# A change to a kernel

A Trainium2 kernel in raw Bass. Each change is traced through the code before it is run; then its result is given, and at the end why.

## The inputs

From the reference program:

~~~python
D_MODEL = 1024
BATCH = 1
SEQ = 1024
DEPTH = 1
D_MIX = D_MODEL
D_CONV = D_MIX // 2
CONV_GROUPS = 8
D_GLA = D_MIX - D_CONV
GLA_HEADS = 4
HEAD_V = D_GLA // GLA_HEADS
HEAD_K = HEAD_V // 2
D_GLA_K = GLA_HEADS * HEAD_K
GATE_RANK = 16
GATE_NORMALIZER = 16.0
CHUNK = 64
D_FF = 2816
CONV_WIDTH = 3
EPS = 1e-6
SPLIT_SIZES = (D_CONV, D_CONV, D_CONV,
               D_GLA_K, D_GLA_K, D_GLA, D_GLA,
               GATE_RANK, GATE_RANK)
D_IN = sum(SPLIT_SIZES)
N_MIXERS = 2
RMS_EPS = 1e-6
MLA_HEADS = 8
QK_NOPE_DIM = 128
QK_ROPE_DIM = 64
V_HEAD_DIM = 128
Q_LORA_RANK = 384
KV_LORA_RANK = 256
ROPE_THETA = 10000.0
Q_BLOCK = 128
MLA_WIDTH = MLA_HEADS * V_HEAD_DIM
MLA_QK_DIM = QK_NOPE_DIM + QK_ROPE_DIM
MLA_IN_WIDTH = Q_LORA_RANK + KV_LORA_RANK + QK_ROPE_DIM + MLA_WIDTH
HYENA_WIDTH = D_MODEL
HYENA_ORDER = 2
SHORT_CONV = 3
POS_EMB_DIM = 33
POS_BANDS = (POS_EMB_DIM - 1) // 2
FILTER_HIDDEN = 64
N_DIRS = 2
DECAY_TARGET = 1e-2
FAST_DECAY_PCT = 0.3
def setup_inputs(seed=0):
    out = dict(first_inputs(seed))
    for name, value in second_inputs(seed + 1).items():
        if name != "x":
            out[name + "_2"] = value
    return out
def setup_inputs(seed=0):
    import zlib
    import numpy as np
    out = dict(_drawn_inputs(seed))
    spreads = {}
    factors = {'gate_bias_fwd': 4.613,
     'gate_bias_bwd': 4.299,
     'l0_norm_2': 8.0,
     'l0_q_norm_2': 8.0,
     'l0_kv_norm_2': 8.0,
     'final_norm_2': 5.9}
    for name, (base, spread) in spreads.items():
        noise = np.random.default_rng([zlib.crc32(name.encode()), seed]).standard_normal(out[name].shape)
        drawn = base * np.exp(spread * noise) if base else spread * noise
        out[name] = jnp.asarray(drawn.astype(out[name].dtype))
    for name, factor in factors.items():
        out[name] = (out[name] * factor).astype(out[name].dtype)
    return out
~~~

## The kernel

This version passes the check below. Parts that the changes do not touch are left out, as marked.

~~~python
from contextlib import ExitStack
import concourse.bass as bass
from concourse import mybir
ACT = mybir.ActivationFunctionType
ALU = mybir.AluOpType
AX = mybir.AxisListType
F32 = mybir.dt.float32
F32R = mybir.dt.float32r
U8 = mybir.dt.uint8
P = 128
T = 1024
HT = 512
D = 1024
KT = D // P
TT = T // P
FF = 2816
FT = FF // P
HEADS = 4
CH = 64
NCH = T // CH
DMA = 16
EPS = 1e-6
MH = 8
ROPE = 64
QR, KVR = 384, 256
QT, KVT = QR // P, KVR // P
CT = QT + KVT
SOFT = (P + ROPE) ** -0.5
RING = 3
STG = 2
# ... lines 31 to 37 stand in the diff
U_L0 = U_DOWN + 2 * FT
U_ATT = U_L0 + 14
U_LAST = U_ATT + 12
NU = U_LAST + 8
DEEP = 5
BY_ACT = (*range(U_OUT + 2, U_L0 + 5),)
KINDS = ("P1", "P2", "P6", "P5", "P7", "P4", "P3")
SW_ORDER = [(q + back, kind) for q in range(SP, FT + 1)
            for back, kind in ((0, "P1"), (-1, "P4"), (0, "P2"), (-1, "P3"), (0, "P6"), (0, "P5"), (0, "P7"))
            if SP <= q + back < FT]
SW_TAKEN = [(q + back, part) for q in range(SP, FT + 1) for back, part in ((-1, "C22"), (-1, "C12"), (0, "C11"))
            if SP <= q + back < FT]
SW_MADE = ("T1", "T3", "B11", "B21", "T4", "T2", "B22")
SW_RIGHT = {"P1": "B11", "P2": "B21", "P3": "B22", "P4": "T4", "P5": "T1", "P6": "T2", "P7": "T3"}
L0_SLOTS = (0, 1, 2, 3, 0, 1, 2, 3, 0, 1, 2, 3, 0, 1)
E_CONV = U_CONV
E_OUT = U_OUT
E_L0 = E_OUT + 2 * KT
E_LAST = E_L0 + 14
GLA_AT = {0: "scores0", 2: "scores1", 4: "keys", 6: "values", 10: "sums", 21: "output", 23: "norm"}
C_PRE, C_POST, C_FPRE, C_FPOST, C_L0, C_FIN = (KT * n for n in range(6))
C_CN = 6 * KT
C_HN = C_CN + CT
C_BIAS = C_HN + 1
C_CA = C_BIAS + HEADS
C_CF = C_CA + 12
NC = C_CF + 6 * FT
LINE_PAD = 88
def block_kernel(nc, xT, w_units, cols, w_gate, cos_t, sin_t, ident_t, mask_t, outT):
    ctx = ExitStack()
    with ctx:
        def sem(name):
            return ctx.enter_context(nc.semaphore(name))
        def sb(name, shape, dt=F32):
            return ctx.enter_context(nc.sbuf_tensor(name, shape, dt))
        def over(*tensors):
            with ExitStack() as s:
                return [s.enter_context(nc.sbuf_tensor(*t)) for t in tensors]
        mix = nc.dram_tensor("mix", (12 * P, T), F32, kind="Internal").ap()
        resid1 = nc.dram_tensor("resid1", (KT, P, T), F32, kind="Internal").ap()
        resid2 = nc.dram_tensor("resid2", (KT, P, T), F32, kind="Internal").ap()
        acts = nc.dram_tensor("acts", (FT, P, T), F32, kind="Internal").ap()
        gates = nc.dram_tensor("gates", (MH, P, T), F32, kind="Internal").ap()
        heads = nc.dram_tensor("heads", (MH, P, T), F32, kind="Internal").ap()
        col = sb("col", [P, NC])
        idn = sb("idn", [P, P])
        ones = sb("ones", [P, P])
        epsc = sb("epsc", [P, 2])
        mask = sb("mask", [P, 2, HT], U8)
        stat = sb("stat", [P, 4, 4])
        dec = sb("dec", [P, 2, NCH])
        sb("to_line", [P, LINE_PAD])
        wstage = sb("wstage", [P, STG, 8, P])
        wh = sb("wh", [P, RING, 8, P], F32R)
        wl = sb("wl", [P, RING, 8, P], F32R)
        rstd = sb("rstd", [P, T])
        root = sb("root", [P, T])
        sq = sb("sq", [P, 2, T])
        xin, = over(("xin", [P, KT, T], F32))
        ko, vt, ki, kq, gc, qi, conv, prod = over(
            ("ko", [P, T], F32), ("vt", [P, T], F32), ("ki", [P, T], F32), ("kq", [P, T], F32),
            ("gc", [P, T], F32), ("qi", [P, T], F32), ("conv", [P, T], F32), ("prod", [P, T], F32))
        yo, = over(("yo", [P, KT, T], F32))
        yoh, = over(("yoh", [P, KT, T], F32R))
        _f, sw3 = over(("pad12", [P, 6, T], F32), ("sw3", [P, 8, P], F32R))
        ch, gspill = over(("ch", [P, CT, T], F32R), ("gspill", [P, 3, T], F32))
        _c, qnh, qnl, qps = over(("pad2", [P, CT, T], F32), ("qnh", [P, 2, HT], F32R),
                                 ("qnl", [P, 2, HT], F32R), ("qps", [P, 2, HT], F32R))
        sb("region1", [P, 8 * T])
        hh, hl = over(("hh", [P, KT, T], F32R), ("hl", [P, KT, T], F32R))
        hhf, hlf = over(("hhf", [P, KT, T], F32), ("hlf", [P, KT, T], F32))
        ybh, ybl = over(("ybh", [P, 4, T], F32R), ("ybl", [P, 4, T], F32R))
        _e, wy = over(("pad9", [P, 8, T], F32), ("wy", [P, 8, 8, P], F32R))
        pth, ptl, vh, vl, pp = over(
            ("pth", [P, TT, HT], F32R), ("ptl", [P, TT, HT], F32R), ("vh", [P, TT, 2 * P], F32R),
            ("vl", [P, TT, 2 * P], F32R), ("pp", [P, 4, T], F32))
        y3, res = over(("y3", [P, KT, T], F32), ("res", [P, KT, T], F32))
        sb("region2", [P, 16 * T])
        yah, yal, cum, m01, lr, wg = over(
            ("yah", [P, 4, T], F32R), ("yal", [P, 4, T], F32R), ("cum", [P, HEADS, T], F32),
            ("m01", [P, T], F32), ("lr", [32, T], F32), ("wg", [32, HEADS, P], F32))
        spill, _y, sgo, _z, spv, scf, scb = over(
            ("spill", [P, 3, T], F32), ("pad3", [P, 4, T], F32), ("sgo", [P, T], F32), ("pad4", [P, HEADS, T], F32),
            ("spv", [P, NCH, P], F32), ("scf", [P, HT], F32), ("scb", [P, HT], F32))
        _w, xr = over(("pad5", [P, 12, T], F32), ("xr", [P, 2, T], F32))
        uu, t3h, t3l, t4l, t1h, t1l, cc = over(
            ("uu", [P, 2, T], F32), ("t3h", [P, 4, HT], F32R), ("t3l", [P, 4, HT], F32R), ("t4l", [P, 4, HT], F32R),
            ("t1h", [P, 4, HT], F32R), ("t1l", [P, 4, HT], F32R), ("cc", [P, 3, T], F32))
        _g, t3f, t4f, _h, t1f = over(("pad13", [P, 4, T], F32), ("t3f", [P, 4, HT], F32), ("t4f", [P, 4, HT], F32),
                                     ("pad14", [P, 2, T], F32), ("t1f", [P, 4, HT], F32))
        _x, wx = over(("pad8", [P, 8, T], F32), ("wx", [P, 4, 8, P], F32R))
        kph, kpl, cost, sint, cl, cq, acc = over(
            ("kph", [P, T], F32R), ("kpl", [P, T], F32R), ("cost", [P, T], F32), ("sint", [P, T], F32),
            ("cl", [P, CT, T], F32R), ("cq", [P, CT, T], F32), ("acc", [P, T], F32))
        _a, _b, knh, knl, rope, qpb = over(
            ("pad6", [P, 4, T], F32), ("pad7", [P, CT, T], F32), ("knh", [P, 2, T], F32R),
            ("knl", [P, 2, T], F32R), ("rope", [P, 2, HT], F32), ("qpb", [P, 2, HT], F32R))
        sb("region3", [P, 15 * T])
        psum = ctx.enter_context(nc.psum_tensor("psum", [P, 8, HT], F32))
        kot, vv, sc = ko, vt, sq[:, 1, :]
        def bank(n):
            return psum[:, n, :]
        def slot(n):
            return psum[:, 2 * n:2 * n + 2, :].rearrange("p a b -> p (a b)")
        def in_slot(n):
            return wh[:, n], wl[:, n]
        EXTRA = ((wx[:, 0], wx[:, 1]), (wx[:, 2], wx[:, 3]))
        DEEP_PLACES = (EXTRA[0], EXTRA[1], in_slot(1), in_slot(2), in_slot(0))
        OUT_PLACES = (in_slot(1), in_slot(2), in_slot(0), *((wy[:, 2 * j], wy[:, 2 * j + 1]) for j in range(4)),
                      in_slot(1), in_slot(2), in_slot(0), EXTRA[0], EXTRA[1], in_slot(1), in_slot(2), in_slot(0),
                      EXTRA[0], EXTRA[1], in_slot(1), in_slot(2), in_slot(0), EXTRA[0])
        def half_slot(n, part):
            return tuple(w[:, n % RING, 4 * part:4 * part + 4] for w in (wh, wl))
        SW_PLACES = {"P1": half_slot(2 * SP - 1, 0), "P2": half_slot(2 * SP - 1, 1),
                     "P6": half_slot(2 * SP, 0), "P5": half_slot(2 * SP, 1),
                     "P7": half_slot(2 * SP + 1, 0), "P4": half_slot(2 * SP + 1, 1), "P3": (sw3[:, 0:4], sw3[:, 4:8])}
        T0, T1 = slice(0, HT), slice(HT, T)
        SW_HIGH = {"B11": hh[:, 0:4, T0], "B21": hh[:, 4:8, T0], "B22": hh[:, 4:8, T1], "T2": hh[:, 0:4, T1],
                   "T1": t1h[:, :, :], "T3": t3h[:, :, :], "T4": yoh[:, 0:4, T0]}
        SW_LOW = {"B11": hl[:, 0:4, T0], "B21": hl[:, 4:8, T0], "B22": hl[:, 4:8, T1], "T2": hl[:, 0:4, T1],
                  "T1": t1l[:, :, :], "T3": t3l[:, :, :], "T4": t4l[:, :, :]}
        SW_FULL = {"B11": yo[:, 0:4, T0], "B21": yo[:, 4:8, T0], "B22": yo[:, 4:8, T1], "T2": yo[:, 0:4, T1],
                   "T1": t1f[:, :, :], "T3": t3f[:, :, :], "T4": t4f[:, :, :]}
        sums_of = {kind: sq[:, n // 2, n % 2 * HT:n % 2 * HT + HT].rearrange("p (k m) -> p k m", k=4)
                   for n, kind in enumerate(("P5", "P6", "P7", "P3"))}
        a_tiles = [(hh, hhf, k) for k in range(4)] + [(hl, hlf, k) for k in range(4)] \
            + [(hh, hhf, k) for k in range(4, 8)] + [(hl, hlf, k) for k in range(4, 7)]
        ain = [f[:, k, T1] for _w, f, k in a_tiles[0::3]]
        ah = [r[:, k, T1] for r, _f, k in a_tiles[1::3]]
        al = [r[:, k, T1] for r, _f, k in a_tiles[2::3]]
        def product_unit(q, kind):
            return U_SW + 7 * (q - SP) + KINDS.index(kind)
        def product_done(q, kind):
            return U_SW + SW_ORDER.index((q, kind)) + 1
        def taken_after(q, part):
            return 2 * SP + SW_TAKEN.index((q, part)) + 1
        def snapped_after(q, n):
            return 3 * (q - SP) + n + 1
        def snap_place(q, n):
            return (root[:, T0], (root[:, T1], rstd[:, T0])[(q - SP) % 2], rstd[:, T1])[n]
        def made(name, piece):
            return 2 * SW_MADE.index(name) + piece + 1
        def loads(u):
            return u if u < U_SW else u - 5 * NS
        def stage(u):
            return wstage[:, loads(u) % STG]
        def staged(u):
            return w_loaded[loads(u) % STG], DMA * (loads(u) // STG + 1)
        def pair_stage(q, s):
            return wstage[:, (U_SW + s) % STG]
        def pair_staged(q, s):
            n = U_SW + 2 * (q - SP) + s
            return w_loaded[n % STG], DMA * (n // STG + 1)
        def product_source(q, kind):
            if kind in sums_of:
                return sums_of[kind]
            return pair_stage(q, kind == "P4")[:, 4 * (kind != "P1"):4 * (kind != "P1") + 4]
        def ring(u):
            return (u + 1) % RING
        def place(u):
            if u < U_OUT:
                return in_slot(u % RING)
            if u < U_FF + 5:
                return OUT_PLACES[u - U_OUT]
            if u < U_SW:
                return in_slot((u - U_FF + 2) % RING)
            if u < U_DOWN:
                return SW_PLACES[KINDS[(u - U_SW) % 7]]
            if u < U_L0 + 4:
                return DEEP_PLACES[(u - U_DOWN) % DEEP]
            return in_slot(ring(u))
        def place_free(u):
            if u < RING:
                return None
            if U_OUT + 3 <= u < U_OUT + 7:
                return U_OUT
            if u == U_OUT + 7:
                return U_OUT + 1
            if u in (U_OUT + 8, U_OUT + 9):
                return u - 6
            if u in (U_OUT + 10, U_OUT + 11):
                return U_OUT + 1
            if U_OUT + 12 <= u < U_FF + 5:
                return u - DEEP + 1
            if U_FF + 5 <= u < U_FF + 8:
                return u - 3
            if U_SW <= u < U_DOWN:
                q, kind = SP + (u - U_SW) // 7, KINDS[(u - U_SW) % 7]
                if q > SP:
# ... lines 227 to 233 stand in the diff
                return U_L0 + (3 if u == U_L0 + 5 else 4)
            return u - RING + 1
        def dram_unit(u):
            return u if u < U_OUT + KT else u - KT if u < U_SW else u - KT - 5 * NS - (FT if u >= U_DOWN + FT else 0)
        def halves_before(n, half):
            return 2 * KT * (n - 1) + KT * half
        def head_parts(k):
            if k < CT:
                return ch[:, k, :], cl[:, k, :]
            if k < CT + 2:
                return knh[:, k - CT, :], knl[:, k - CT, :]
            return kph[:, :], kpl[:, :]
        def chunk_kv(c):
            q = c // 2
            return bank(4 + 2 * (c % 2) + q // 4)[:, q % 4 * P:q % 4 * P + P]
        w_loaded = [sem(f"w_loaded{i}") for i in range(STG)]
        w_high, w_split, w_act = sem("w_high"), sem("w_split"), sem("w_act")
        unit_done = sem("unit_done")
        col_in, const_in, tile_in = sem("col_in"), sem("const_in"), [sem(f"tile_in{k}") for k in range(KT)]
        ones_set, m01_set, pad_set = sem("ones_set"), sem("m01_set"), sem("pad_set")
        mask_set = sem("mask_set")
        h_hi, h_lo, sq_ready, sq_used = sem("h_hi"), sem("h_lo"), sem("sq_ready"), sem("sq_used")
        root_ready, rstd_ready, evac = sem("root_ready"), sem("rstd_ready"), sem("evac")
        go_silu, spilled = sem("go_silu"), [sem(f"spilled{j}") for j in range(3)]
        gate_done, gate_fn, la_ready, cum_ready = sem("gate_done"), sem("gate_fn"), sem("la_ready"), sem("cum_ready")
        prod_ready, conv_mid, conv_sum = sem("prod_ready"), sem("conv_mid"), sem("conv_sum")
        ya_hi, ya_lo = sem("ya_hi"), sem("ya_lo")
        q_in, k_in, v_in, g_in = sem("q_in"), sem("k_in"), sem("v_in"), [sem("g_in0"), sem("g_in1")]
        gate_evac = sem("gate_evac")
        exp_q, exp_k, to_last, exp_last = sem("exp_q"), sem("exp_k"), sem("to_last"), sem("exp_last")
        qi_ready, ki_ready, to_first = sem("qi_ready"), sem("ki_ready"), sem("to_first")
        kout_ready = sem("kout_ready")
        kt_done, vt_done, kot_ready, vv_ready = sem("kt_done"), sem("vt_done"), sem("kot_ready"), sem("vv_ready")
        kv_done, state_step, sc_done, sc_masked = sem("kv_done"), sem("state_step"), sem("sc_done"), sem("sc_masked")
        sc_ready, o_done, osq_ready, osum_done = sem("sc_ready"), sem("o_done"), sem("osq_ready"), sem("osum_done")
        oroot, o_norm, yb_hi, yb_lo = sem("oroot"), sem("o_norm"), sem("yb_hi"), sem("yb_lo")
        yb_last = sem("yb_last")
        acc_step, half_sum, half_root, half_rstd = sem("acc_step"), sem("half_sum"), sem("half_root"), sem("half_rstd")
        half_tile, norm_sum = sem("half_tile"), sem("norm_sum")
        xr_in = [[sem(f"xr_in{k}{half}") for half in range(2)] for k in range(2)]
        res_scaled, res_ready, res_out = sem("res_scaled"), sem("res_ready"), sem("res_out")
        sw_sum, sw_hi, sw_lo, sw_snap = sem("sw_sum"), sem("sw_hi"), sem("sw_lo"), sem("sw_snap")
        w_sum, val_taken, halves_done = sem("w_sum"), sem("val_taken"), sem("halves_done")
        up_evac, tap_sum, act_silu, a_mul = sem("up_evac"), sem("tap_sum"), sem("act_silu"), sem("a_mul")
        act_out = [sem(f"act_out{j}") for j in range(2)]
        a_hi, a_lo, down_done = sem("a_hi"), sem("a_lo"), sem("down_done")
        y_even, y_odd = sem("y_even"), sem("y_odd")
        rope_in, rope_part, kp_sum, kp_hi, kp_lo = sem("rope_in"), sem("rope_part"), sem("kp_sum"), sem("kp_hi"), sem("kp_lo")
        csq_ready, cacc_step, csum_done, c_root, c_rstd = sem("csq_ready"), sem("cacc_step"), sem("csum_done"), sem("c_root"), sem("c_rstd")
        c_norm, c_hi, c_lo = sem("c_norm"), sem("c_hi"), sem("c_lo")
        gate_silu, gate_out = sem("gate_silu"), [sem(f"gate_out{j}") for j in range(3)]
        piece_done, piece_hi, piece_out = sem("piece_done"), sem("piece_hi"), sem("piece_out")
        qp_part, qp_sum, qp_hi, qp_lo = sem("qp_part"), sem("qp_sum"), sem("qp_hi"), sem("qp_lo")
        s_done, s_max, s_bias, s_exp = sem("s_done"), sem("s_max"), sem("s_bias"), sem("s_exp")
        s_inv, p_ready, t_done, pt_hi, pt_lo = sem("s_inv"), sem("p_ready"), sem("t_done"), sem("pt_hi"), sem("pt_lo")
        pv_done, og_ready = sem("pv_done"), sem("og_ready")
        gate_in, head_out = [sem(f"gate_in{g}") for g in range(2)], [sem(f"head_out{g}") for g in range(2)]
        o_in, oh_ready, ol_ready = [sem("o_in0"), sem("o_in1")], sem("oh_ready"), sem("ol_ready")
        half_done, y_scaled = sem("half_done"), sem("y_scaled")
        def residual_in(m):
            return tile_in[m], DMA * (2 + sum(i % DEEP == m for i in range(2 * FT)))
        fin_half, out_half = sem("fin_half"), sem("out_half")
        fsq_ready, facc_step, fin_ready, out_done = sem("fsq_ready"), sem("facc_step"), sem("fin_ready"), sem("out_done")
        block = ctx.enter_context(nc.Block())
        def wait(eng, s, v):
            if not isinstance(v, int) or v > 0:
                eng.wait_ge(s, v)
        PIECES = (
            ((1, 0, "N1", 6), (2, 0, "R1", 7), (2, 1, "V0", 7), (3, 0, "V1", 6), (3, 1, "K0", 7), (4, 0, "V2", 6),
             (4, 1, "K1", 7), (5, 0, "V3", 6), (5, 1, "N0", 7)),
            ((1, 0, "N1", 6), (3, 0, "K0", 6), (4, 0, "K1", 7), (5, 0, "N0", 6), (6, 0, "R0", 7)))
        AHEAD = ("K0", "K1", "N0", "R0")
        FIRST = ("R0", "N0", "K0", "K1")
        PAIR = len(PIECES[0]) + len(PIECES[1])
        def pieces(pair, par, step, place, last):
            base, found = pair * PAIR + (len(AHEAD) + len(PIECES[0]) * par), []
            for j, (at, where, kind, bk) in enumerate(PIECES[par]):
                if (at, where) == (step, place) and not (last and par and kind in AHEAD):
                    before = max((k + 1 for k in range(j) if PIECES[par][k][3] == bk), default=bk - 7)
                    found.append((base + j, kind, bk, base + before))
# ... lines 314 to 320 left out
        def _(sync):
# ... lines 322 to 329 left out
            def load_pair(q):
                sync.wait_ge(w_split, U_SW if q == SP else product_unit(q - 1, "P4") + 1)
# ... lines 332 to 387 left out
            def load_activation(i):
# ... lines 389 to 394 left out
                else:
                    sync.wait_ge(unit_done, product_done(FT - 1, "P6") if i < 3 else U_DOWN)
# ... lines 397 to 407 left out
            for i in range(2 * FT):
                load_activation(i)
                load_unit(U_DOWN + i)
                if FT + 9 <= i < FT + 9 + KT:
                    move_residual(2, 0, i - FT - 9, resid1, resid2)
            for u in range(U_L0, U_L0 + 7):
# ... lines 414 to 416 left out
            for u in range(U_L0 + 7, NU):
# ... lines 418 to 423 left out
        def _(pool):
# ... lines 425 to 434 left out
            def split_one(u):
                high, low = place(u)
# ... lines 437 to 445 left out
                pool.tensor_tensor(low, stage(u), high.bitcast(F32), ALU.subtract).then_inc(w_split, 1)
# ... lines 447 to 501 left out
            pool.wait_ge(w_split, U_DOWN)
            for u in range(U_DOWN, U_L0 + 4):
                split_one(u)
            pool.wait_ge(half_root, 4)
            split_one(U_L0 + 4)
            pool.wait_ge(h_lo, 5 * KT)
            for u in range(U_L0 + 5, NU):
# ... lines 509 to 514 left out
        def _(pe):
# ... lines 516 to 573 left out
            for u in range(2, U_CONV):
# ... lines 575 to 577 left out
                unit(slot(u % 3), u % RING, H)
# ... lines 579 to 642 left out
            for c in range(12):
                for k in range(KT):
# ... lines 645 to 650 left out
                    mm = products(slot((c + 1) % 2), (U_CONV + c) % RING, k, H, k, k == 0, k == KT - 1)
# ... lines 652 to 656 left out
            def out_half(half, m, ks):
                t = slice(half * HT, half * HT + HT)
                high, low = place(U_OUT + half * KT + m)
# ... lines 660 to 664 left out
                for k in ks:
# ... lines 666 to 668 left out
                    for n, (w, x) in enumerate(((high, xh), (high, xl), (low, xh))):
# ... lines 670 to 718 left out
            def ff_unit(j, count):
                pe.wait_ge(w_split, count + (U_FF + 1))
                pe.wait_ge(up_evac, count - 3)
                unit(slot(j % 4), (j + 2) % RING, H)
# ... lines 723 to 742 left out
            def product(q, kind):
# ... lines 744 to 747 left out
                elif kind == "P2":
                    pe.wait_ge(up_evac, taken_after(q - 2, "C11") if q >= SP + 2 else 2 * q - 3)
                elif kind == "P5":
# ... lines 751 to 753 left out
                else:
                    pe.wait_ge(sw_snap, snapped_after(q, ("P6", "P7", "P4").index(kind)))
                out = bank(second if kind == "P2" else third if kind in ("P5", "P3") else first)
                high, low = SW_PLACES[kind]
                xh, xl = SW_HIGH[SW_RIGHT[kind]], SW_LOW[SW_RIGHT[kind]]
                for k in range(4):
                    if q == SP and k % 2 == 0:
                        pe.wait_ge(sw_lo, made(SW_RIGHT[kind], k // 2))
                    for n, (w, x) in enumerate(((high, xh), (high, xl), (low, xh))):
                        mm = pe.matmul(out, w[:, k, :], x[:, k, :], start=kind in ("P1", "P2", "P5") and k == n == 0,
# ... lines 764 to 767 left out
            def down(half, k, tiles):
                i = half * FT + k
                high, low = DEEP_PLACES[i % DEEP]
                for m in tiles:
                    for n, (w, x) in enumerate(((high, ah), (high, al), (low, ah))):
# ... lines 773 to 778 left out
            for half in range(2):
                for k in range(FT):
                    pe.wait_ge(w_split, U_DOWN + half * FT + k + 1)
# ... lines 782 to 802 left out
            next_layer(2, U_L0, [place(U_L0 + j) for j in range(4)],
                       lambda bk: (y_odd, 4 + bk // 2 + 1) if bk % 2 else (y_even, 4 + bk // 2 + 1), (0, 5), 1,
                       ((acc_step, 12 + 12), (fsq_ready, 2 * KT)))
            fifth_unit(U_L0, 5, (evac, E_L0 + 1))
            for j in range(5, len(L0_SLOTS)):
                pe.wait_ge(w_split, U_L0 + j + 1)
# ... lines 809 to 811 left out
                unit(slot(L0_SLOTS[j]), ring(U_L0 + j), H)
# ... lines 813 to 960 left out
        def _(act):
# ... lines 962 to 1137 left out
            high_tiles(6, 7)
            out_tile(1, 5)
            weight_high(U_FF + 1)
            out_tile(1, 6)
            weight_high(U_FF + 2)
            weight_high(U_FF + 3)
            out_tile(1, 7)
            norm_root(1, 0, 3)
            half_roots(1, 7, 2)
            weight_high(U_FF + 4)
            for k in range(KT):
                residual_tile(1, 1, k, C_FPRE)
            norm_root(1, 1, 0)
            weight_high(U_FF + 5)
            def ff_centre(p, s, counted):
                tap = C_CF + 6 * p + 3 * s + 1
                if s and p >= 2:
                    act.wait_ge(act_out[p % 2], DMA * (p // 2))
                if not s:
                    wait(act, a_mul, p)
                act.activation((cc[:, 0, :], cc[:, 1 + p % 2, :])[s], uu[:, 1 - s, :], ACT.Copy,
                               scale=col[:, tap:tap + 1]).then_inc(conv_mid, 1)
            def old_centre(p, s):
                act.wait_ge(up_evac, 2 * p + s + 1)
                if p == 0 and s == 0:
                    act.wait_ge(half_tile, 1)
                ff_centre(p, s, 0)
            def ff_silu(p):
                act.wait_ge(tap_sum, p * 4 + (2 if p < SP else 4))
                act.activation(cc[:, 0, :], cc[:, 0, :], ACT.Silu).then_inc(act_silu, 1)
            def ff_store(p):
                act.wait_ge(a_mul, p + 1)
                act.dma_start(acts[p], cc[:, 1 + p % 2, :]).then_inc(act_out[p % 2], DMA)
            def down_parts(i, weight_last=False):
                if not weight_last:
                    weight_high(U_DOWN + i)
                act.wait_ge(tile_in[i % DEEP], DMA * (i // DEEP + 2))
                act.wait_ge(unit_done, U_DOWN + i - DEEP + 1 if i >= DEEP else
                            product_done(FT - 1, "P6") if i < 3 else U_DOWN)
                act.activation(ah[i % DEEP], ain[i % DEEP], ACT.Copy).then_inc(a_hi, 1)
                if weight_last:
                    weight_high(U_DOWN + i)
            def right_high(name, after, *free):
                act.wait_ge(sw_sum, after)
                for f in free:
                    act.wait_ge(*f)
                for piece in range(2):
                    k = slice(2 * piece, 2 * piece + 2)
                    act.activation(SW_HIGH[name][:, k, :], SW_FULL[name][:, k, :], ACT.Copy).then_inc(sw_hi, 1)
            def product_high(q, kind):
                u = product_unit(q, kind)
                if kind in sums_of:
                    act.wait_ge(w_sum, 4 * (q - SP) + ("P5", "P6", "P7", "P3").index(kind) + 1)
                else:
                    act.wait_ge(*pair_staged(q, kind == "P4"))
                act.wait_ge(unit_done, place_free(u))
                if (q, kind) == (SP, "P3"):
                    act.wait_ge(sw_lo, 2 * len(SW_MADE))
                act.activation(place(u)[0], product_source(q, kind), ACT.Copy).then_inc(w_act, 1)
            def snap(q, n):
                act.wait_ge(unit_done, product_done(q, ("P1", "P6", "P7")[n]))
                if n == 1 and q >= SP + 2:
                    act.wait_ge(up_evac, taken_after(q - 2, "C12"))
                elif n != 1 and q > SP:
                    act.wait_ge(up_evac, taken_after(q - 1, ("C11", None, "C22")[n]))
                elif n:
                    act.wait_ge(up_evac, 2 * SP)
                act.activation(snap_place(q, n), bank(4 * (q % 2)), ACT.Copy).then_inc(sw_snap, 1)
            def value_taken(q):
                act.wait_ge(unit_done, product_done(q, "P4"))
                act.wait_ge(tap_sum, (q - 1) * 4 + (4 if q == SP else 2))
                act.activation(uu[:, 0, T0], bank(4 * (q % 2)), ACT.Copy).then_inc(val_taken, 1)
            def sw_centre(q, s):
                if s:
                    act.wait_ge(val_taken, q - SP + 1)
                act.wait_ge(up_evac, taken_after(q, "C22" if s else "C12"))
                ff_centre(q, s, 0)
            weight_high(U_FF + 6)
            weight_high(U_FF + 7)
            for p in range(SP - 1):
# ... lines 1218 to 1226 stand in the diff
                if p >= 2:
                    weight_high(U_FF + 2 * p + 5) if p < SP - 2 else product_high(SP, "P2")
                ff_store(p)
            right_high("B11", KT, (halves_done, 1))
            right_high("B21", KT)
            right_high("T4", KT + 4, (sw_lo, made("B11", 1)))
            old_centre(SP - 1, 0)
            product_high(SP, "P6")
            product_high(SP, "P5")
            right_high("T2", KT + 3, (unit_done, U_SW))
            product_high(SP, "P7")
            product_high(SP, "P4")
            snap(SP, 0)
            old_centre(SP - 1, 1)
            right_high("B22", KT)
            snap(SP, 1)
            product_high(SP, "P3")
            product_high(SP + 1, "P1")
            product_high(SP + 1, "P2")
            ff_silu(SP - 1)
            for q in range(SP + 1, FT):
                snap(q - 1, 2)
                product_high(q, "P6")
                product_high(q, "P5")
                snap(q, 0)
                product_high(q, "P7")
                ff_store(q - 2)
                value_taken(q - 1)
                sw_centre(q - 1, 1)
                product_high(q, "P4")
                product_high(q, "P3")
                sw_centre(q - 1, 0)
                snap(q, 1)
                if q + 1 < FT:
                    product_high(q + 1, "P1")
                    product_high(q + 1, "P2")
                ff_silu(q - 1)
            snap(FT - 1, 2)
            down_parts(0)
            ff_store(FT - 2)
            value_taken(FT - 1)
            sw_centre(FT - 1, 1)
            down_parts(1)
            sw_centre(FT - 1, 0)
            down_parts(2)
            ff_silu(FT - 1)
            down_parts(3)
            ff_store(FT - 1)
            down_parts(4)
            def down_tiles(half):
                t = slice(half * HT, half * HT + HT)
                def taken(m):
                    act.wait_ge(*((down_done, half * (KT - 1) + m + 1)))
                    act.activation(yo[:, m, t], bank(m), ACT.Copy).then_inc(y_even, 1)
                def squared(m):
                    if m % 2:
                        act.wait_ge(y_odd, half * 4 + m // 2 + 1)
                    else:
                        act.wait_ge(y_even, half * 4 + m // 2 + 1)
                    if m >= 3:
                        act.wait_ge(acc_step, 12 + half * 6 + m - 2)
                    act.activation(sq[:, m % 2, t] if m else root[:, t], yo[:, m, t], ACT.Square).then_inc(fsq_ready, 1)
                for m in range(0, KT, 2):
                    taken(m)
                    if half and m < 6:
                        squared(m // 2)
                for m in range(3 if half else 0, KT):
                    squared(m)
            for i in range(DEEP, 2 * DEEP):
                down_parts(i)
            act.wait_ge(res_out, 2 * KT * DMA)
            for j in range(2):
                act.wait_ge(act_out[j], FT // 2 * DMA)
            first_residuals(resid1)
            for i in range(2 * DEEP, FT + 4):
                down_parts(i)
            down_tiles(0)
            down_parts(FT + 4)
            half_roots(0, KT - 1, 3)
            for i in range(FT + 5, FT + 8):
# ... lines 1307 to 1312 left out
            for j in range(4):
                weight_high(U_L0 + j)
            down_tiles(1)
            norm_root(2, 0, 1)
            weight_high(U_L0 + 4)
            half_roots(1, 7, 4)
            act.wait_ge(unit_done, U_L0)
# ... lines 1320 to 1481 left out
        def _(dve):
# ... lines 1483 to 1628 left out
            def residual_tile(n, half, k, post, gain):
                t = slice(half * HT, half * HT + HT)
                before = halves_before(n, half)
                low = lambda k: low_of(yo[:, k, t], gain, k, t, KT + before + k + 1)
# ... lines 1633 to 1636 left out
                if k:
                    low(k - 1)
# ... lines 1639 to 1646 left out
                if k == KT - 1:
                    low(k)
# ... lines 1649 to 1659 left out
            out_added(1, 1)
            low_tiles(2, 3)
            out_added(1, 2)
            low_tiles(4, 5)
            out_added(1, 3)
            low_tiles(6, 7)
            for m in range(4, KT - 1):
                out_added(1, m)
            norm_inverse(1, 0)
            half_inverse(1, 2)
            for k in range(KT):
                residual_tile(1, 1, k, C_POST, C_FPRE)
            def half_scaled(out, half, signal):
                t = slice(half * HT, half * HT + HT)
                dve.tensor_tensor(out[:, t], bank(half), rstd[:, t], ALU.mult).then_inc(signal, 1)
            dve.wait_ge(half_done, 1)
            half_scaled(uu[:, 1, :], 0, half_tile)
            norm_inverse(1, 1)
            dve.wait_ge(rstd_ready, 3)
            dve.wait_ge(res_out, 2 * KT * DMA)
            def ff_parts(p):
                return cc[:, 0, :], cc[:, 1 + p % 2, :]
            def projected(p, s):
                dve.wait_ge(unit_done, U_FF + 2 * p + s + 1)
                if p or s:
                    scaled(uu[:, 1 - s, :], slot((2 * p + s) % 4), up_evac)
                else:
                    half_scaled(uu[:, 1, :], 1, up_evac)
            def taps(p, s, nth):
                tap = lambda n: col[:, p * 6 + (C_CF + 3 * s + n):p * 6 + (C_CF + 3 * s + n + 1)]
                part = ff_parts(p)[s]
                dve.wait_ge(conv_mid, HEADS + 2 * p + nth + 1)
                for n in (0, 2):
                    if n:
                        dve.wait_ge(tap_sum, p * 4 + 2 * nth + 1)
                    to, of = (slice(1, T), slice(0, T - 1)) if n == 0 else (slice(0, T - 1), slice(1, T))
                    dve.scalar_tensor_tensor(part[:, to], uu[:, 1 - s, of], tap(n), part[:, to], ALU.mult,
                                             ALU.add).then_inc(tap_sum, 1)
            def gated_unit(p):
                part = ff_parts(p)
                dve.wait_ge(tap_sum, p * 4 + 4)
                dve.wait_ge(act_silu, p + 1)
                dve.tensor_tensor(part[1], part[1], part[0], ALU.mult).then_inc(a_mul, 1)
            def normalised(*tiles):
                for k in tiles:
                    dve.scalar_tensor_tensor(yo[:, k, :], yo[:, k, :], col[:, C_FPRE + k:C_FPRE + k + 1], rstd[:, :],
                                             ALU.mult, ALU.mult).then_inc(sw_sum, 1)
            def right_sum(out, a, b, after):
                dve.wait_ge(sw_sum, after)
                dve.tensor_tensor(out, a, b, ALU.subtract).then_inc(sw_sum, 1)
            def right_low(name, *pieces):
                for piece in pieces:
                    k = slice(2 * piece, 2 * piece + 2)
                    dve.wait_ge(sw_hi, made(name, piece))
                    dve.tensor_tensor(SW_LOW[name][:, k, :], SW_FULL[name][:, k, :], f32(SW_HIGH[name][:, k, :]),
                                      ALU.subtract).then_inc(sw_lo, 1)
            def product_low(q, kind):
                u = product_unit(q, kind)
                dve.wait_ge(w_act, BY_ACT.index(u) + 1)
                dve.tensor_tensor(place(u)[1], product_source(q, kind), f32(place(u)[0]), ALU.subtract).then_inc(w_split, 1)
            def left_sums(q):
                a, b = pair_stage(q, 0), pair_stage(q, 1)
                dve.wait_ge(*pair_staged(q, 0))
                dve.wait_ge(*pair_staged(q, 1))
                dve.tensor_tensor(sums_of["P5"], b[:, 0:4], b[:, 4:8], ALU.add).then_inc(w_sum, 1)
                dve.wait_ge(w_sum, 4 * (q - SP) + 1)
                dve.tensor_tensor(sums_of["P6"], sums_of["P5"], a[:, 0:4], ALU.subtract).then_inc(w_sum, 1)
                dve.tensor_tensor(sums_of["P7"], a[:, 0:4], b[:, 0:4], ALU.subtract).then_inc(w_sum, 1)
                dve.wait_ge(w_sum, 4 * (q - SP) + 2)
                dve.tensor_tensor(sums_of["P3"], a[:, 4:8], sums_of["P6"], ALU.subtract).then_inc(w_sum, 1)
            def taken_part(q, part):
                n, product, t, s = {"C11": (1, "P2", T0, 0), "C22": (2, "P5", T1, 1), "C12": (2, "P3", T1, 0)}[part]
                with_snap = {"C11": 0, "C22": 2, "C12": 1}[part]
                dve.wait_ge(unit_done, product_done(q, product))
                dve.wait_ge(sw_snap, snapped_after(q, with_snap))
                dve.wait_ge(tap_sum, (q - 1) * 4 + (4 if s == (q == SP) else 2))
                dve.tensor_tensor(uu[:, 1 - s, t], bank(4 * (q % 2) + n), snap_place(q, with_snap),
                                  ALU.add).then_inc(up_evac, 1)
            def a_low(i):
                dve.wait_ge(a_hi, i + 1)
# ... lines 1740 to 1746 stand in the diff
                    right_sum(b["T1"], b["T2"], b["B11"], KT)
                elif job == "T3":
                    right_sum(b["T3"], b["B22"], b["T2"], KT)
                elif job == "T2":
                    right_sum(b["T2"], b["B22"], b["T1"], KT + 2)
                elif job == "T4":
                    right_sum(b["T4"], b["B21"], b["T2"], KT + 3)
                elif job in ("T1 low", "T3 low"):
                    right_low(job[0:2], 0, 1)
                else:
                    normalised(*job)
            for p in range(SP - 1):
                projected(p, 0)
                if p == 0:
                    projected(0, 1)
                if p < len(LATER):
                    later(LATER[p][0])
                taps(p, 0, 0)
                if p:
                    projected(p, 1)
                if p < len(LATER):
                    later(LATER[p][1])
                taps(p, 1, 1)
                gated_unit(p)
            dve.wait_ge(w_split, U_SW)
            product_low(SP, "P1")
            product_low(SP, "P2")
            left_sums(SP)
            right_low("B11", 0, 1)
            right_low("B21", 0, 1)
            right_low("T4", 0, 1)
            projected(SP - 1, 0)
            product_low(SP, "P6")
            product_low(SP, "P5")
            right_low("T2", 0, 1)
            product_low(SP, "P7")
            product_low(SP, "P4")
            projected(SP - 1, 1)
            taps(SP - 1, 0, 0)
            taken_part(SP, "C11")
            right_low("B22", 0, 1)
            product_low(SP, "P3")
            product_low(SP + 1, "P1")
            product_low(SP + 1, "P2")
            taps(SP - 1, 1, 1)
            left_sums(SP + 1)
            gated_unit(SP - 1)
            for q in range(SP + 1, FT):
                taken_part(q - 1, "C22")
                for kind in ("P6", "P5", "P7"):
                    product_low(q, kind)
                taps(q - 1, 1, 0)
                product_low(q, "P4")
                taken_part(q - 1, "C12")
                product_low(q, "P3")
                taps(q - 1, 0, 1)
                taken_part(q, "C11")
                if q + 1 < FT:
                    product_low(q + 1, "P1")
                    product_low(q + 1, "P2")
                gated_unit(q - 1)
                if q + 1 < FT:
                    left_sums(q + 1)
            taken_part(FT - 1, "C22")
            a_low(0)
            taps(FT - 1, 1, 0)
            a_low(1)
            taken_part(FT - 1, "C12")
            taps(FT - 1, 0, 1)
            a_low(2)
            gated_unit(FT - 1)
            a_low(3)
            def down_tiles(half):
                t = slice(half * HT, half * HT + HT)
                def taken(m):
                    dve.wait_ge(*((down_done, half * (KT - 1) + m + 1) if m < KT - 1 else (unit_done, U_DOWN + (1 + half) * FT)))
                    dve.tensor_copy(yo[:, m, t], bank(m)).then_inc(y_odd, 1)
                def added(m):
                    dve.wait_ge(fsq_ready, half * KT + m + 1)
                    if m > 1:
# ... lines 1827 to 1862 left out
            dve.wait_ge(unit_done, U_L0 + 1)
# ... lines 1864 to 1866 left out
            dve.wait_ge(unit_done, U_L0 + 2)
# ... lines 1868 to 1872 left out
            for n in range(CT):
                if n:
                    dve.wait_ge(unit_done, U_L0 + n + 2)
# ... lines 1876 to 1883 left out
            def gate_tile(m):
                dve.wait_ge(unit_done, U_L0 + 7 + m)
# ... lines 1886 to 1907 left out
            def low(dst, src, high_, count, wait, signal):
# ... lines 1909 to 1918 left out
            def one_low(q, half, high, highs, lows):
                dve.wait_ge(qp_hi, high)
                for a, b in zip(highs, lows):
                    low = dve.tensor_tensor(q[b:b + 32, half, :], rope[a:a + 32, 0, :], f32(q[a:a + 32, half, :]),
                                            ALU.subtract)
                low.then_inc(qp_lo, 1)
            def second_low(pair, half):
                one_low(qpb, half, pair * 4 + (2 * half + 2), (32, 96), (0, 64))
            def piece(number, kind, bk, out_before, pair, par):
# ... lines 1928 to 1939 left out
                low(out, bank(bk), high, plain(number, pair, par, kind), piece_hi, piece_out)
# ... lines 1941 to 1957 left out
            def turned(pair, par, n):
                q = slice(n % 4 * P, n % 4 * P + P)
                low(ptl[:, :, q], slot(2).rearrange("p (k q) -> p k q", k=TT), pth[:, :, q],
# ... lines 1961 to 1989 left out
            def head_low(k):
                low(head_parts(k)[1], sq[:, k % 2, :], head_parts(k)[0], k + 1, oh_ready, ol_ready)
# ... lines 1992 to 2005 left out
            for g in range(2):
# ... lines 2007 to 2009 left out
                low(head_parts(7)[1][:, t], root[:, t], head_parts(7)[0][:, t], MH + g, oh_ready, ol_ready)
# ... lines 2011 to 2121 left out
~~~

## The check

Each version is built for the chip and then run in the instruction-level simulator with its race detector on. The run must end, and the outputs must be finite and agree with the reference within bounds. A version can fail by a data race, a semaphore race, a deadlock, NaN or inf, wrong values, a read of memory that it has not written, or a refusal by the build. The simulator fills memory that was never written with NaN and refuses most reads of bytes that still belong to an earlier tile.

## Change 1, to the kernel above

~~~diff
--- before.py
+++ after.py
@@ -31,7 +31,7 @@
 U_CONV = 13
 U_OUT = 25
 U_FF = U_OUT + 16
-SP = 7
+SP = 5
 NS = FT - SP
 U_SW = U_FF + 2 * SP
 U_DOWN = U_SW + 7 * NS
@@ -227,7 +227,7 @@
                     return product_done(q - 1, kind)
                 return U_SW - 2 if kind in ("P1", "P2") else U_SW - 1 if kind in ("P6", "P5") else U_SW
             if U_DOWN <= u < U_DOWN + DEEP:
-                return product_done(FT - 1, ("P5", "P5", "P2", "P5", "P4")[u - U_DOWN])
+                return product_done(FT - 1, ("P5", "P5", "P5", "P4", "P2")[u - U_DOWN])
             if U_DOWN <= u < U_L0 + 5:
                 return u - DEEP + 1
             if u in (U_L0 + 5, U_L0 + 6):
@@ -1218,9 +1218,9 @@
                 old_centre(p, 0)
                 if p >= 2:
                     weight_high(U_FF + 2 * p + 4) if p < SP - 2 else product_high(SP, "P1")
-                if p == 3:
+                if p == 1:
                     right_high("T1", KT + 1, (unit_done, U_FF + 5))
-                if p == 4:
+                if p == 2:
                     right_high("T3", KT + 2)
                 ff_silu(p)
                 old_centre(p, 1)
@@ -1740,7 +1740,7 @@
                 dve.wait_ge(unit_done, U_DOWN + i - DEEP + 1 if i >= DEEP else
                             product_done(FT - 1, "P6") if i < 2 else U_DOWN)
                 dve.tensor_tensor(al[i % DEEP], ain[i % DEEP], f32(ah[i % DEEP]), ALU.subtract).then_inc(a_lo, 1)
-            LATER = (((0, 1), (2, 3)), ((4, 5), (6, 7)), ("T1", "T3"), ("T2", "T1 low"), ("T4", "T3 low"))
+            LATER = (((0, 1, 2, 3), (4, 5, 6, 7)), ("T1", "T3"), ("T2", "T1 low"), ("T4", "T3 low"))
             def later(job):
                 b = SW_FULL
                 if job == "T1":
~~~

### Trace

1. The diff, hunk by hunk.
 - `SP` 7→5: NS 15→17, U_SW 55→51, U_DOWN 160→170, U_L0 204→214. Every later unit number moves by 10. It touches `SW_PLACES`, `place`, `loads`, the banks and all counts built on SP.
 - `place_free` for U_DOWN..U_DOWN+4: a new tuple of last products.
 - ACT: the highs of T1 and T3 move to p==1 and p==2 (`t1h`, `t3h`, `sw_hi`).
 - DVE: `LATER` goes from five entries to four (`yo`, `t1f`, `t3f`, `sw_sum`, `sw_lo`).

2. Staging and banks. `loads(U_DOWN)` = 170-85 = 85, formerly 160-75 = 85. U_SW keeps its parity, so `pair_stage` is unchanged. The last ordinary units, j=8 and 9, use slots 0 and 1, as j=12 and 13 did. q=5 takes banks 4..6. P2 waits `up_evac` 2*5-3 = 7, which covers unit 6 in banks 4 and 5. This closes.

3. Weight slots at the start of the seven products. `half_slot(9)` is slot 0, `half_slot(10)` is 1, `half_slot(11)` is 2. Ordinary unit j sits in (j+2)%3: j=7 in 0, j=8 in 1, j=9 in 2. The waits U_SW-2, U_SW-1 and U_SW cover exactly those. This closes.

4. The new tuple. `DEEP_PLACES` is EXTRA0, EXTRA1, slots 1, 2, 0. EXTRA0 and EXTRA1 are the bytes of `t1h` and `t1l`, read by P5. Slot 1 now holds P6/P5 (last P5), slot 2 P7/P4 (last P4), slot 0 P1/P2 (last P2). The tuple ("P5","P5","P5","P4","P2") matches. `down_parts(3)` now waits for P4, which `value_taken(FT-1)` already waited for, so no deadlock.

5. `LATER` and the highs. p runs 0..3. At p=0 eight tiles are normalised, after `projected(0, 1)`, giving sw_sum 8. At p=1, T1 and T3 make 9 and 10; p=2 T2 makes 11; p=3 T4 makes 12. These match the waits KT+1..KT+4. Is EXTRA0 free at p=1? Unit U_FF+4 is `OUT_PLACES[20]`, EXTRA0, and ACT waits (unit_done, U_FF+5). `t1f` lies on EXTRA1, last used by U_FF; DVE has already waited U_FF+3. `T1 low` at p=2 needs sw_hi 2, posted in ACT's p=1; `T3 low` at p=3 needs ACT's p=2. Unit 4 needs only up_evac 1 if its count is 4. No cycle shows.

6. ACT's weights in that loop: p=2 makes U_FF+8 and U_FF+9, p=3 makes P1 and P2. That meets U_SW = U_FF+10, so `BY_ACT.index` stays in order.

7. The units after the down projection. Do places still join at U_L0+4? Below it, `DEEP_PLACES[(u - U_DOWN) % DEEP]`: U_L0+0 → 44%5 = 4, slot 0; +1 EXTRA0; +2 EXTRA1; +3 → 47%5 = 2, slot 1. From U_L0+4, `in_slot(ring(u))` with `ring(u)` = (u+1)%3, which depends on the absolute number. Before: (208+1)%3 = 2, slot 2, last held by U_L0-1 (43%5 = 3). After: (218+1)%3 = 0, slot 0, which holds U_L0+0. A shift of 10 is not a multiple of 3, so the join rotates.

8. Does any wait protect slot 0? `place_free(U_L0+4)` falls under `U_DOWN <= u < U_L0 + 5`: u-DEEP+1 = U_L0, so unit_done ≥ 214 means U_L0-1 is done. U_L0+0 is not included. ACT issues `weight_high(U_L0 + 4)` right after `norm_root(2, 0, 1)` and before `half_roots(1, 7, 4)`. Pool's `split_one(U_L0 + 4)` waits `half_root` 4, also no proof that U_L0+0 has finished. PE reads `place(U_L0)`, slot 0, through `next_layer(2, U_L0, ...)`. The body of `next_layer` is left out, but both writers' printed waits precede completion of U_L0+0. The Trainium skill's big picture page says engines are independent and synchronise only through semaphores, so ACT's write of `wh` slot 0 and PE's reads are unordered.

9. The next one: U_L0+5 has ring (219+1)%3 = 1, slot 1, held by U_L0+3. Its wait is `U_L0 + (3 if u == U_L0 + 5 ...)`, which covers only units through U_L0+2; it needed U_L0+4. A second overlap. U_L0+6 goes to slot 2, last held by U_L0-1, and is safe.

10. Weighing. The hunks' own changes close. The fault is in unedited code: `ring` is keyed to an absolute number, and its joining waits assume slots 2, 0, 1 where the new version gives 0, 1, 2. Nothing waits in a cycle, since the waits are all earlier counts. Wrong products could follow from overwritten weights, but the unordered write to slot 0 against PE's reads of U_L0 is met first. The forecast is a data race there.

Verdict before the run: it fails with a data race (chance of passing: 5 in 100).

### Result

The version failed with a data race.

~~~text
RaceCondition: Single-core race (core 0)
WRITE(wh) without proper synchronization with prior op READ(wh) which is PE instruction #4868, but this WRITE is only synchronized with PE instructions through #4866.
Prior Instruction I-6578 :  PE Matmult out=[dt.float32@psum_set:[[4096, 128], [1, 512]]] in=[dt.float32r@hl_set:[[8192, 128], [1, 512]], dt.float32r@wh_set:[[3072, 128], [1, 128]]] start_tensor_calc=False stop_tensor_calc=False tile_size=(128, 128) tile_position=(0, 0) 
Current Instruction I-11300 : ACT Activation wait:S[unit_done]>=214 out=[dt.float32r@wh_set:[[3072, 128], [1, 1024]]] in=[dt.float32@wstage_set+1024:[[2048, 128], [1, 1024]], 0, 1, 0] func=ActivationFunctionType.Copy  update:S[w_act]++1
~~~

## Trying a fix

Steps 7 to 9 found it: the ACT write waiting `unit_done` >= 214 is U_L0+4's high part, entering `wh` slot 0. The PE read, #4868, is past the covered #4866. Anchoring `ring` to U_L0 mends both displaced slots, U_L0+4 and U_L0+5, without new waits.

~~~diff
--- before.py
+++ after.py
@@ -194,5 +194,5 @@
             return pair_stage(q, kind == "P4")[:, 4 * (kind != "P1"):4 * (kind != "P1") + 4]
         def ring(u):
-            return (u + 1) % RING
+            return (u - U_L0 + 1) % RING
         def place(u):
             if u < U_OUT:
~~~

Since 204 is a multiple of 3, the new formula gives every late unit its old slot: U_L0+4, +5 and +6 take 2, 0 and 1, as the waits in `place_free` assume. `place` and the printed PE calls share `ring`, so they still agree. The risk is a left-out line that takes an absolute unit number modulo RING, or a fault elsewhere that the race hid. The race arose after the seven products, which makes an earlier fault less likely. Chance of passing: 88 in 100.

The patched version passed the check.

The run confirms that the anchored `ring` removes the reported race and that no further fault showed in the simulator; the patched version was not run on a chip. It cures the fault, adds no wait and keeps all of change 1. "both displaced slots" is too narrow: every unit from U_L0+4 on had moved, U_L0+6 for one from slot 1 to slot 2. By the printed waits only U_L0+4 and U_L0+5 were left uncovered; from U_L0+6 on the waits still sufficed.

## Why change 1 failed

The rule, from the Trainium skill's overview page, is that engines are independent and unsynchronised access to the same memory is a real hazard, so reuse of a weight slot needs a wait that covers its previous reader. Before the change that cover rested on 204 being a multiple of 3, which made the absolute formula agree with one counted from U_L0. A chip could overwrite weights still in use (not run).

The trace in hindsight. The trace reached the real cause in steps 7 and 8. The `weight_high` and `next_layer` bodies are left out, so step 8 rested on `place_free` being the wait that ACT uses; the message settles that. Step 5 stayed conditional on unit 4's count, and the patched version passing with those lines unchanged settles it for the simulator. Step 9's second overlap was not reported by the run. The patched version does not have it: U_L0+5 goes to slot 0, and its wait for 217 covers U_L0.

To carry over. When a constant shifts the unit numbering, recompute each slot chosen by an absolute number modulo the ring at the join with a differently indexed table, and compare its previous holder with the unit that the wait proves finished.
